# A change to a kernel

A Trainium2 kernel in raw Bass. Each change is traced through the code before it is run; then its result is given, and at the end why.

## The inputs

From the reference program:

~~~python
D_MODEL = 1024
BATCH = 1
SEQ = 512
DEPTH = 1
PLE_DIM = 256
M_HEADS = 4
M_HEAD_DIM = 128
M_WIDTH = M_HEADS * M_HEAD_DIM
M_CONV = 4
M_CHUNK = 64
DA_HEADS = 4
DA_HEAD_DIM = 64
DA_V_DIM = 2 * DA_HEAD_DIM
DA_QK_WIDTH = DA_HEADS * 2 * DA_HEAD_DIM
DA_WIDTH = DA_HEADS * DA_V_DIM
Q_BLOCK = 128
REL_BUCKETS = 32
REL_MAX_DIST = 128
D_FF = 2816
FFN_CONV = 3
N_BRANCHES = 2
EPS = 1e-6
NEG_BIG = -1e30
SPLITS = (M_WIDTH, M_WIDTH, M_WIDTH, M_WIDTH, M_HEADS, M_HEADS,
          DA_QK_WIDTH, DA_QK_WIDTH, DA_WIDTH, N_BRANCHES * D_MODEL)
IN_COLS = sum(SPLITS)
_first_inputs = first_inputs
DEPTH_2 = 2
N_MIXERS = 3
BLOCK = 128
NORM_EPS = 1e-6
SB_HEADS = 16
SB_HEAD_DIM = 64
SB_WIDTH = SB_HEADS * SB_HEAD_DIM
MLA_HEADS = 8
MLA_NOPE_DIM = 128
MLA_ROPE_DIM = 64
MLA_QK_DIM = MLA_NOPE_DIM + MLA_ROPE_DIM
MLA_V_DIM = 128
MLA_Q_RANK = 256
MLA_KV_RANK = 128
MLA_WIDTH = MLA_HEADS * MLA_V_DIM
ROPE_THETA = 10000.0
SWA_HEADS = 16
SWA_KV_HEADS = 4
SWA_HEAD_DIM = 64
H_A = 8
def setup_inputs(seed=0):
    out = dict(first_inputs(seed))
    for name, value in second_inputs(seed + 1).items():
        if name != "x":
            out[name + "_2"] = value
    for name, value in third_inputs(seed + 2).items():
        if name != "x":
            out[name + "_3"] = value
    return out
def setup_inputs(seed=0):
    import zlib
    import numpy as np
    out = dict(_drawn_inputs(seed))
    spreads = {}
    factors = {'m_conv_b': 7.518,
     'norm_ple_g': 8.0,
     'l0_norm_2': 8.0,
     'l1_norm_2': 8.0,
     'l1_q_a_norm_2': 8.0,
     'l1_kv_a_norm_2': 8.0,
     'l1_q_head_norm_2': 8.0,
     'l1_k_head_norm_2': 8.0,
     'norm_post_g_3': 23.424,
     'b_ada_3': 8.0,
     'norm_pre_g_3': 8.0,
     'sgu_ln_g_3': 6.527,
     'sgu_ln_b_3': 6.444,
     'sgu_b_3': 6.519,
     'fox_b_f_3': 3.939,
     'gnorm_a_g_3': 5.737,
     'gnorm_b_g_3': 5.94}
    for name, (base, spread) in spreads.items():
        noise = np.random.default_rng([zlib.crc32(name.encode()), seed]).standard_normal(out[name].shape)
        drawn = base * np.exp(spread * noise) if base else spread * noise
        out[name] = __import__('jax').numpy.asarray(drawn.astype(out[name].dtype))
    for name, factor in factors.items():
        out[name] = (out[name] * factor).astype(out[name].dtype)
    return out
~~~

## The kernel

This version passes the check below. Parts that the changes do not touch are left out, as marked.

~~~python
from contextlib import ExitStack
import numpy as np
import concourse.bass as bass
from concourse import mybir
F32 = mybir.dt.float32
F32R = mybir.dt.float32r
ALU = mybir.AluOpType
ACT = mybir.ActivationFunctionType
AX = mybir.AxisListType
P = 128
S = 512
D = 1024
DT = D // P
NQ = S // P
# ... lines 15 to 43 left out
def offsets(cols):
    at, out = 0, {}
    for name, n in cols.items():
        out[name] = at
        at += n
    return out, at
# ... lines 50 to 54 left out
G_PLE = G_FFN1 + 3 * CH
G_PGATE = G_PLE + 1
G_SBG = G_PGATE + 4
G_SBV, G_SBQK, G_OUT2 = G_SBG + 4, G_SBG + 8, G_SBG + 16
G_LAT = G_OUT2 + 4
# ... lines 60 to 66 stand in the diff
SHIFT_BANKS = ((2, 6), (4, 6, 7), (6, 7))
# ... lines 68 to 73 stand in the diff
NPANEL = G_FFN3 + 3 * CH
ARENA_N = 17472
def build(nc, x_in, p_in, par_in, con_in, hot_in, rows_in, sguw_in, w_in, ada_in, rel_tmp, out, stage):
    with ExitStack() as ctx:
        def sb(name, shape, dt=F32):
            return ctx.enter_context(nc.sbuf_tensor(name, shape, dt))
        sems = {}
        def sem(name):
            if name not in sems:
                sems[name] = ctx.enter_context(nc.semaphore(name))
            return sems[name]
        X = sb("X", [P, DT, S])
        HH = sb("HH", [P, DT, S], F32R)
        HL = sb("HL", [P, DT, S], F32R)
        YH = sb("YH", [P, DT, S], F32R)
        YL = sb("YL", [P, DT, S], F32R)
# ... lines 90 to 97 left out
        MOD = sb("MOD", [P, 72])
        COLS = sb("COLS", [P, 64])
        SHIFT = sb("SHIFT", [P, 48], F32R)
        ARENA = sb("ARENA", [P, ARENA_N])
        PS = ctx.enter_context(nc.psum_tensor("PS", [P, 8, S], F32))
# ... lines 103 to 111 left out
        LAT = 5
# ... lines 113 to 126 left out
        ACC2, FIRST, SQ, ACC1, NT, NRS = a(S), a(S), a.tiles(3), a(S), a.tiles(3), a(S)
# ... lines 128 to 149 left out
        GS, MIX, MT = a.tiles(4), a.tiles(8), a.tiles(2)
# ... lines 151 to 174 left out
        UG, VGT, FV = a.tiles(4), a.tiles(NQ, 512), a.tiles(NQ, 512)
# ... lines 176 to 183 left out
        def psb(b, rows=slice(0, P)):
            return PS[rows, b, :]
        @block.sync
        def _(sp):
            sp.dma_start(PAR[:, :], par_in).then_inc(sem("par_dma"), 16)
            sp.dma_start(WT[0][:, 0:PANEL // 2], w_in[0][:, 0:PANEL // 2]).then_inc(sem("w_dma0"), 16)
            for q in range(4):
                sp.dma_start(X[:, 2 * q:2 * q + 2, :], x_in[:, 2 * q:2 * q + 2, :]).then_inc(sem(f"x_dma{q}"), 16)
# ... lines 192 to 211 left out
            def store():
                for k in range(DT):
# ... lines 214 to 217 left out
                    sp.dma_start(out[:, k, :], X[:, k, :]).then_inc(sem("out_dma"), 16)
# ... lines 219 to 230 left out
        def _(pool):
# ... lines 232 to 244 left out
        def _(pe):
# ... lines 246 to 248 left out
            def open_panel(g):
                pe.wait_ge(sem("w_lo"), g + 1)
                return g
            def open_pieces(g):
                pe.wait_ge(sem("w_hi"), g + 1)
                opened.update(g=g, piece=0)
                return g
# ... lines 256 to 263 left out
            def take():
                t = tiles[0]
                tiles[0] += 1
                b = t % 2
                if t >= 2:
                    pe.wait_ge(sem(f"a_free{b}"), t // 2)
                return b
            def exact3(o, w, r, first, last, part=None):
                i0 = nc.tensor.matmul(o, w[0], r[0], start=first, stop=False, skip_group_check=True)
                if part and part[2]:
                    piece(part[0], part[1])
                nc.tensor.matmul(o, w[0], r[1], start=False, stop=False, skip_group_check=True)
                if part and not part[2]:
                    piece(part[0], part[1])
                i2 = nc.tensor.matmul(o, w[1], r[0], start=False, stop=last, skip_group_check=True)
                return i0, i2
            def wtile(s, kt, ncol, k, c0, c1, base=0):
                w = lambda t: t[s][:, base + k * ncol + c0:base + k * ncol + c1]
                return w(WH), w(WL)
            def used(g, i0):
                if not (isinstance(g, int) and g == 0):
                    i0.then_inc(sem("w_used"), 1)
            def feature_tiles(g, s, kt, ncol, rh, rl, cols, base=0, first_of_panel=True, bank=None, done="a_done"):
                for j, c in enumerate(cols):
                    b = take() if bank is None else bank(j)
                    for k in range(kt):
                        if kt == DT:
                            h_tile(k)
                        i0, i2 = exact3(psb(b), wtile(s, kt, ncol, k, c, c + P, base), (rh(k), rl(k)), k == 0, k == kt - 1,
# ... lines 293 to 295 left out
                    i2.then_inc(sem(done), 1)
            def token_tiles(g, s, kt, ncol, width, nt):
                per = S // width
                for t0 in range(0, NQ, per):
                    for c in range(0, ncol, width):
                        b = take()
                        for q in range(per):
                            tok = slice(P * (t0 + q), P * (t0 + q + 1))
                            for k in range(kt):
                                h_tile(k)
                                i0, i2 = exact3(PS[:, b, q * width:(q + 1) * width], (nt[0][:, k, tok], nt[1][:, k, tok]),
# ... lines 307 to 310 left out
                        i2.then_inc(sem("a_done"), 1)
            h_hi, h_lo = (lambda k: HH[:, k, :]), (lambda k: HL[:, k, :])
            y_hi, y_lo = (lambda k: YH[:, k, :]), (lambda k: YL[:, k, :])
            def square(k):
                pe.wait_ge(sem("sq_ready"), n["sq"] + k + 1)
                i = nc.tensor.matmul(psb(3), ONES, SQP[:, k, :], start=k == 0, stop=k == DT - 1, skip_group_check=True)
                if k == DT - 1:
                    i.then_inc(sem("ms_ready"), 1)
                    n["sq"] += DT
            def post_sum(bank, meanwhile):
                n["sq"] += DT
                n["acc"] += POST_ACC
                n["post"] = n.get("post", 0) + 1
                pe.wait_ge(sem("sq_acc"), n["acc"])
                for k in range(POST_ACC, DT):
                    if k > POST_ACC:
                        pe.wait_ge(sem("sq_ready"), n["sq"] - DT + k + 1)
                    part = SQ[:, (k - 1) % 3, :] if k > POST_ACC else ACC1
                    for t in range(NQ):
                        m = nc.tensor.matmul(PS[:, bank + t, 0:1], part[:, P * t:P * (t + 1)], ONES[:, 0:1], start=k == POST_ACC,
                                             stop=k == DT - 1, skip_group_check=True)
                m.then_inc(sem("ms_ready"), 1)
# ... lines 333 to 345 stand in the diff
                n["sq"] += DT
                n["acc"] += DT - 1
                if second:
                    pe.wait_ge(sem("sq_acc2"), DT - 1)
                    nc.tensor.matmul(psb(2), ONES, ACC2, start=True, stop=True)
# ... lines 351 to 355 left out
            def raw_tile(g, c, b, src=(HH, HL), ncol=256, opens=False, sums=None, last=False, shift=None, warm=0):
                s = g % 2
                if shift is not None:
                    shift_sums(g, c, *shift)
                keep_warm(psb(b), warm)
                for k in range(DT):
                    h_tile(k)
                    w = wtile(s, DT, ncol, k, c, c + P)
                    i0 = nc.tensor.matmul(psb(b), w[0], src[0][:, k, :], start=k == 0, stop=False, skip_group_check=True)
                    i1 = nc.tensor.matmul(psb(b), w[0], src[1][:, k, :], start=False, stop=False, skip_group_check=True)
                    piece(g, k * ncol + c + P)
                    i2 = nc.tensor.matmul(psb(b), w[1], src[0][:, k, :], start=False, stop=k == DT - 1, skip_group_check=True)
                    if opens and k == 0:
                        used(g, i0)
                    if last and k:
                        i1.then_inc(sem("raw_used"), 1)
                    if sums == "tiles":
                        if g == G_IF and k == 0:
                            pe.wait_ge(sem("ones_dma"), 16)
                        square(k)
                    if sums in ("one", "two") and k == 5:
                        norm_sum(sums == "two")
                i2.then_inc(sem("a_done"), 1)
# ... lines 379 to 382 left out
            def h_tile(k):
                if n["pending"]:
                    pe.wait_ge(sem("h_ready"), n["h"] + k + 1)
                    if k == DT - 1:
                        n["pending"] = False
                        n["h"] += DT
            def panel_h(g):
                open_pieces(g)
                feature_tiles(g, g % 2, 8, 256, h_hi, h_lo, (0, P))
            def v_panel(g):
                open_pieces(g)
                token_tiles(g, g % 2, 8, 256, 256, (HH, HL))
            def out_gemm(g0, src, ready):
                for g in range(g0, g0 + 4):
                    open_pieces(g)
                    for c in (0, P):
                        b = take()
                        for k in range(DT):
                            if g == g0 and c == 0:
                                pe.wait_ge(sem(ready), k + 1)
                            i0, i2 = exact3(psb(b), wtile(g % 2, 8, 256, k, c, c + P), (src[0][:, k, :], src[1][:, k, :]), k == 0, k == DT - 1,
# ... lines 404 to 406 left out
                        i2.then_inc(sem("a_done"), 1)
            def keep_warm(o, count):
                for _ in range(count):
                    nc.tensor.matmul(o, IDENT_R, CONR[:, 0:S], start=True, stop=True, skip_group_check=True)
            def out_step(g, src, ready, c, b, k):
                pe.wait_ge(sem(ready), k + 1)
                i0, i2 = exact3(psb(b), wtile(g % 2, 8, 256, k, c, c + P), (src[0][:, k, :], src[1][:, k, :]), k == 0, k == DT - 1)
                if c == 0 and k == 0:
                    used(g, i0)
                if k == DT - 1:
                    i2.then_inc(sem("a_done"), 1)
            def ahead_steps(g, c, b, k0, k1, frees=False):
                for k in range(k0, k1):
                    i0, i2 = exact3(psb(b), wtile(g % 2, 8, 256, k, c, c + P), (YH[:, k, :], YL[:, k, :]), k == 0, k == DT - 1,
# ... lines 421 to 423 left out
                if k1 == DT:
                    i2.then_inc(sem("ahead_done"), 1)
            fresh_h()
            open_panel(G_IF)
            raw_tile(G_IF, 0, take(), ncol=P, opens=True, sums="tiles")
# ... lines 429 to 472 left out
            def vd_tile(q, half):
# ... lines 474 to 477 left out
                for t in range(2):
                    tok = slice(P * (2 * half + t), P * (2 * half + t + 1))
                    for k in range(DT):
                        i0, i2 = exact3(PS[:, b, 256 * t:256 * t + 256], (HH[:, k, tok], HL[:, k, tok]), wtile(g % 2, 8, 256, k, 0, 256),
# ... lines 482 to 484 left out
                i2.then_inc(sem("a_done"), 1)
# ... lines 486 to 511 left out
            def da_panel(v):
# ... lines 513 to 516 left out
                for step in range(DA_STEPS[i], DA_STEPS[i + 1]):
# ... lines 518 to 522 left out
                    i0, i2 = exact3(psb(dq["b"]), wtile(g % 2, 8, 256, k, P * c, P * c + P), (h_hi(k), h_lo(k)), k == 0, k == DT - 1)
                    if step == 0:
                        used(g, i0)
                    if k == DT - 1:
                        i2.then_inc(sem("a_done"), 1)
            def da_score(v):
# ... lines 529 to 533 left out
                for c in range(2):
                    r = slice(64 * c, 64 * c + 64)
                    m = nc.tensor.matmul(PS[:, b + c, 0:w], QB_[r, h % 2, P * j:w], KB_[r, h % 2, 0:w], start=True, stop=False,
                                         skip_group_check=True)
                pe.wait_ge(sem("dbias_ready"), h + 1)
                o = 512 * (h % 2) + 384 - P * j
                for c in range(2):
                    for part in (LBH, LBL):
                        m = nc.tensor.matmul(PS[:, b + c, 0:w], FLIP_R, part[:, o:o + w], start=False, stop=part is LBL,
                                             skip_group_check=True)
# ... lines 544 to 554 left out
            def da_squares(h):
                b = take()
                pe.wait_ge(sem("dsq_ready"), h + 1)
                nc.tensor.matmul(psb(b), ONES, SQB_, start=True, stop=True).then_inc(sem("a_done"), 1)
            def merge_steps(mb, c, k0, k1):
# ... lines 560 to 563 left out
                for k in range(k0, k1):
                    i0, i2 = exact3(psb(mb[c]), wtile(G_MERGE % 2, 8, 256, k, c, c + P), (h_hi(k), h_lo(k)), k == 0, k == DT - 1,
# ... lines 566 to 568 left out
                if k1 == DT:
                    i2.then_inc(sem("a_done"), 1)
# ... lines 571 to 607 left out
            def ffn(g0, sums="one", shift=None, raws=2, src=(HH, HL)):
                t0 = tiles[0]
                def up(c, par_g):
                    raw = isinstance(c, int) and c == 0
                    for q in range(4):
# ... lines 613 to 621 left out
                            raw_tile(g, P * (q % 2), b, src, opens=q % 2 == 0 and (q > 0 or sums != "tiles"), sums=None if q else sums,
                                     last=src[0] is HH and q == raws - 1,
                                     shift=None if shift is None or (sums == "tiles" and not q) else (shift, SHIFT_BANKS[shift][q]),
                                     warm=WARM if sums == "tiles" and not q else 0)
# ... lines 626 to 628 left out
                        for k in range(8):
                            h_tile(k)
                            i0, i2 = exact3(psb(b), wtile(s, 8, 256, k, P * (q % 2), P * (q % 2) + P), (h_hi(k), h_lo(k)), k == 0, k == 7)
                            if q % 2 == 0 and k == 0:
                                used(g, i0)
                        i2.then_inc(sem("a_done"), 1)
                down0 = n.get("down", 0)
                b0 = (8 * CH + 4) * (down0 // CH)
                def down(c, s, last=False):
# ... lines 638 to 640 left out
                    for j in range(8):
                        b = 4 + j % 4
                        pe.wait_ge(sem("b_read"), b0 + 8 * c + j + 1)
                        for k in range(2):
                            i0, i2 = exact3(psb(b), wtile(s, 2, D, k, P * j, P * j + P), (YH[:, 4 * last + k, :], YL[:, 4 * last + k, :]), k == 0, k == 1)
                            if j == 0 and k == 0:
                                used(g, i0)
                        i2.then_inc(sem("b_done"), 1)
# ... lines 649 to 676 left out
            for p in range(SB_PAIRS):
                pe.wait_ge(sem("sqk_ready"), 2 * (p + 1))
                for i in (1, 3, 2, 0):
                    if p and i == 0:
                        pe.wait_ge(sem("so_read"), p)
                    for e in range(2):
                        b0, r = 2 + 3 * e, slice(64 * e, 64 * e + 64)
                        z = PSF[:, S * b0 + ZOFF[i]:S * b0 + ZOFF[i] + BLK[i]]
                        nc.tensor.matmul(z, SK_[r, p % 2, P * i:P * (i + 1)], SQ_[r, p % 2, P * i:S], start=i != 3, stop=False,
                                         skip_group_check=True)
# ... lines 687 to 715 left out
                if p < SB_PAIRS - 1:
                    for k in range(5, 8):
                        i0, i2 = exact3(psb(bk), wtile(g % 2, 8, 256, k, P, 2 * P), (h_hi(k), h_lo(k)), False, k == 7)
                    i2.then_inc(sem("a_done"), 1)
# ... lines 720 to 743 left out
            for k0, k1 in ((0, 2), (2, 3)):
# ... lines 745 to 747 left out
                m.then_inc(sem("a_done"), 1)
            for g in range(G_MLG + 1, G_MLG + 4):
                raw_panel(g)
            def mla_v(t0, t1):
                s = G_MLV % 2
                for t in range(t0, t1):
                    for c in range(2):
                        b = take()
                        i0, i2 = exact3(psb(b), (YH[:, LAT + 2, P * t:P * (t + 1)], YL[:, LAT + 2, P * t:P * (t + 1)]),
# ... lines 757 to 760 left out
                        i2.then_inc(sem("a_done"), 1)
# ... lines 762 to 771 left out
            def mla_sums(h):
# ... lines 773 to 778 left out
                m.then_inc(sem("a_done"), 1)
            def mla_spread(h):
                b = take()
                pe.wait_ge(sem("hdiag_ready"), h + 1)
                for t in range(NQ):
                    m = nc.tensor.matmul(PS[:, b, P * t:P * (t + 1)], ONES, RK[:, P * t:P * (t + 1)], start=True, stop=True,
                                         skip_group_check=True)
                m.then_inc(sem("a_done"), 1)
# ... lines 787 to 839 left out
                    mla_spread(h + 1)
            mla_values(n["att"] - 1)
            out_gemm(G_OUT3, (YH, YL), "mly_ready")
            ffn(G_FFN2, shift=0)
            def shift_ahead(g, m):
# ... lines 845 to 859 stand in the diff
            pe.wait_ge(sem("ln_ready"), NQ)
            pe.wait_ge(sem("sgw_ready"), 1)
            for q in range(4):
                b = take()
                for t in range(NQ):
                    for e in range(2):
                        hd = 2 * q + e
                        m = nc.tensor.matmul(PS[64 * e:64 * e + 64, b, P * t:P * (t + 1)], VGT[:, t, 64 * hd:64 * hd + 64], SGW[:, hd, :],
                                             start=True, stop=True, skip_group_check=True)
                m.then_inc(sem("a_done"), 1)
            fq = dict(b=0)
            def fox_panel(v):
# ... lines 872 to 874 left out
                g = G_FQK + p
                for step in range(FOX_STEPS[i], FOX_STEPS[i + 1]):
# ... lines 877 to 881 left out
                    i0, i2 = exact3(psb(fq["b"]), wtile(g % 2, 8, 256, k, P * c, P * c + P), (h_hi(k), h_lo(k)), k == 0, k == DT - 1)
                    if step == 0:
                        used(g, i0)
                    if k == DT - 1:
                        i2.then_inc(sem("a_done"), 1)
            def fox_score(v):
# ... lines 888 to 894 left out
                nc.tensor.matmul(o, LBH[:, S + w:S + w + 1].to_broadcast([P, P]), LBH[:, k], start=False, stop=False,
                                 skip_group_check=True)
                nc.tensor.matmul(o[:, q], IDENT_R, NEGM_R, start=False, stop=True, skip_group_check=True).then_inc(sem("s_ready"), 1)
# ... lines 898 to 917 left out
            for v in range(FOX_TILES):
# ... lines 919 to 922 left out
                if v == 6:
                    gate_sums(0, range(4), take()).then_inc(sem("a_done"), 1)
# ... lines 925 to 954 left out
            ffn(G_FFN3, sums="tiles", shift=2)
# ... lines 956 to 966 left out
        def _(act):
            n = dict(nt=0, ms=0, acc=0, ru=0, rr=0, att=0, x=0)
            tiles = [0]
            def f(o, i, fn, **kw):
                return nc.scalar.activation(o, i, fn, **kw)
# ... lines 972 to 976 left out
            def next_panel(g):
                if g + 1 < n_panels:
                    high(g + 1, (g + 1) % 2)
            def take():
                t = tiles[0]
                tiles[0] += 1
                act.wait_ge(sem("a_done"), t + 1)
                return t % 2
            def skip(k):
                tiles[0] += k
            def free(i, b):
                i.then_inc(sem(f"a_free{b}"), 1)
# ... lines 989 to 993 left out
            def square(src, k):
                if k >= 4:
                    act.wait_ge(sem("sq_acc"), n["acc"] + k - 3)
                f(SQ[:, (k - 1) % 3, :] if k else ACC1, src[:, k, :], ACT.Square).then_inc(sem("sq_ready"), 1)
# ... lines 998 to 1002 left out
            def squares(src, k0=0, k1=DT):
                for k in range(k0, k1):
                    fresh(k)
                    square(src, k)
            def raw(gain, k0=0, k1=DT, dst=HH):
                for k in range(k0, k1):
                    fresh(k)
                    f(dst[:, k, :], X[:, k, :], ACT.Copy, scale=gain(k)).then_inc(sem("hh_ready"), 1)
                    square(X, k)
# ... lines 1012 to 1021 stand in the diff
                f(COLS[:, 31:32], par("eps"), ACT.Sqrt)
            def root():
                act.wait_ge(sem("ms_ready"), n["ms"])
                f(NRS, psb(3), ACT.Sqrt, scale=1.0 / D, bias=par("eps")).then_inc(sem("root_ready"), 1)
            def take_raw():
                n["rr"] += 1
# ... lines 1028 to 1035 stand in the diff
                            act.wait_ge(sem("raw_used"), n["ru"] + k + 1)
                        else:
                            act.wait_ge(sem("a_done"), last + 1)
                    if shift is None:
                        i = nc.scalar.copy(HH[:, k, :], NT[:, k % 3, :])
                    else:
                        i = f(HH[:, k, :], NT[:, k % 3, :], ACT.Identity, bias=shift(k))
                    i.then_inc(sem("hh_ready"), 1)
                    if k == 5 and meanwhile:
                        meanwhile()
                n["nt"] += DT
                if last is not None:
                    n["ru"] += DT - 1
            def out_gemm(g0, gain, ahead=False):
# ... lines 1050 to 1059 left out
            def v_panel(g, dst, c0):
                next_panel(g)
                for q in range(2):
                    b = take()
                    free(nc.scalar.copy(dst[:, 2 * q:2 * q + 2, c0:c0 + 256], PS[:, b, :].rearrange("p (t n) -> p t n", t=2)), b)
            def gate_panel(g, dst, fn):
                next_panel(g)
                for q in range(2):
                    b = take()
                    free(f(dst[q], psb(b), fn), b)
# ... lines 1070 to 1072 left out
            for k in range(DT):
# ... lines 1074 to 1076 left out
                f(HH[:, k, :], X[:, k, :], ACT.Copy, scale=par("norm_mix", k)).then_inc(sem("hh_ready"), 1)
                f(SQP[:, k, :], X[:, k, :], ACT.Square).then_inc(sem("sq_ready"), 1)
# ... lines 1079 to 1093 left out
            f(LROW[4][0:4, :], LROW[4][0:4, :], ACT.Ln, bias=1.0).then_inc(sem("lf_ready"), 1)
# ... lines 1095 to 1156 left out
            def qk_copy(g, Q, K, w, name, scale=1.0):
                next_panel(g)
                for dst, sc in ((Q, scale), (K, 1.0)):
                    b = take()
                    f(dst[:, w % 2, :], psb(b), ACT.Copy, scale=sc).then_inc(sem(f"a_free{b}"), 1)
# ... lines 1162 to 1255 left out
            def ffn(g0, conv, shift=None, opened=False):
# ... lines 1257 to 1259 left out
                def mid(c):
                    for q in range(2):
                        if conv:
                            act.wait_ge(sem("cv_ready"), v0 + 2 * c + q + 1)
                            f(GE[:, q, :], CV[:, 2 + q, :], ACT.Gelu_apprx_tanh).then_inc(sem("ge_ready"), 1)
                        else:
                            act.wait_ge(sem("a_done"), t0 + 4 * c + q + 1)
# ... lines 1267 to 1327 left out
            def raw_final(k):
                fresh(k)
                f(YH[:, k, :], X[:, k, :], ACT.Copy, scale=COLS[:, 32 + k:33 + k]).then_inc(sem("hh_ready"), 1)
# ... lines 1331 to 1333 left out
                f(SQ2[:, (k - 1) % 2, :] if k else ACC2, X[:, k, :], ACT.Square, scale=par("norm_final", k)).then_inc(sem("sq_ready2"), 1)
# ... lines 1335 to 1349 left out
            f(NRS, NRS, ACT.Sqrt, scale=1.0 / D, bias=par("eps2")).then_inc(sem("root_ready"), 1)
            f(FIRST, psb(3), ACT.Sqrt, scale=1.0 / D, bias=par("eps")).then_inc(sem("first_ready"), 1)
# ... lines 1352 to 1365 left out
            for p in range(SB_PAIRS):
# ... lines 1367 to 1373 left out
                for e in range(2):
                    f(AZ[e], AZ[e], ACT.Ln, bias=1.0).then_inc(sem("sln_ready"), 1)
# ... lines 1376 to 1440 left out
            def mla_exp(v):
# ... lines 1442 to 1446 left out
                f(PB[:, v % 2, 0:P * (j + 1)], PS[:, 2 + v % 2, 0:P * (j + 1)], ACT.Exp, scale=COLS[:, c:c + 1],
                  bias=COLS[:, 16 + j:17 + j], accum_out=COLS[:, j:j + 1]).then_inc(sem("pe_exp"), 1)
# ... lines 1449 to 1459 left out
            for v in range(n["att"]):
# ... lines 1461 to 1464 left out
                if j == 1 and h + 1 < MLA_HEADS:
                    skip(1)
# ... lines 1467 to 1472 left out
                act.wait_ge(sem("ptr_ready"), v + 1)
                nc.scalar.copy(PT[:, v % 2, 0:P * (j + 1)], PS[:, 4 + v % 2, 0:P * (j + 1)]).then_inc(sem("pt_ready"), 1)
                if j == 0 and h + 1 < MLA_HEADS:
                    mla_root(h + 1)
            out_gemm(G_OUT3, lambda k: MOD[:, 8 + k:9 + k])
# ... lines 1478 to 1494 stand in the diff
            act.wait_ge(sem("fz_ready"), 1)
            f(NCUM[0:8, :], NCUM[0:8, :], ACT.Exp, scale=-1.0)
            act.drain()
            f(NCUM[0:8, :], NCUM[0:8, :], ACT.Ln, bias=1.0).then_inc(sem("fl_ready"), 1)
            for q in range(2):
                if q:
                    next_panel(G_VG + 1)
                for e in range(2):
                    b = take()
# ... lines 1504 to 1511 stand in the diff
                v_panel(G_FV + q, FV, 256 * q)
            qk_copy(G_FQK, FQ, FK, 0, "fqk_ready")
            skip(4)
            def fox_panel(v):
                p, i = (v + 1) // 8 + 1, (v + 1) % 8
                if p >= FOX_HEADS // 2:
                    return
                if i == 0:
                    next_panel(G_FQK + p)
# ... lines 1521 to 1525 left out
            def fox_exp(v):
# ... lines 1527 to 1529 left out
                f(PB_[:, v % 2, 0:P * (j + 1)], PS[:, 2 + v % 2, 0:P * (j + 1)], ACT.Exp, scale=FOX_D ** -0.5,
                  bias=COLS[:, 16 + j:17 + j], accum_out=COLS[:, j:j + 1]).then_inc(sem("pe_exp"), 1)
# ... lines 1532 to 1565 left out
            for k in range(4):
                act.wait_ge(sem("gn_ready"), k + 1)
                nc.scalar.copy(YH[:, 4 + k, :], YB[:, k, :]).then_inc(sem("gh_ready"), 1)
# ... lines 1569 to 1583 left out
            for k in range(LAST):
                act.wait_ge(sem("last_added"), k + 1)
                nc.scalar.copy(X[:, k, :], psb(LAST_BANKS[k])).then_inc(sem("x_added"), 1)
        @block.vector
        def _(dve):
# ... lines 1589 to 1591 left out
            def take():
                t = tiles[0]
                tiles[0] += 1
                dve.wait_ge(sem("a_done"), t + 1)
                return t % 2
            def skip(k):
                tiles[0] += k
            def free(i, b):
                i.then_inc(sem(f"a_free{b}"), 1)
# ... lines 1601 to 1605 left out
            def scale(name=True):
                b = take()
                i = tt(psb(b), psb(b), NRS, ALU.mult)
                if name:
                    i.then_inc(sem("raw_ready"), 1)
                return b
            def raw_lo(k, gain, dst=(HH, HL)):
                dve.wait_ge(sem("hh_ready"), n["hh"] + k + 1)
                stt(out=dst[1][:, k, :], in0=X[:, k, :], scalar=gain(k), in1=dst[0][:, k, :].bitcast(F32),
                    op0=ALU.mult, op1=ALU.subtract).then_inc(sem("h_ready"), 1)
            def accumulate(k):
                dve.wait_ge(sem("sq_ready"), n["sq"] + k + 1)
                if k:
                    tt(ACC1, ACC1, SQ[:, (k - 1) % 3, :], ALU.add).then_inc(sem("sq_acc"), 1)
            def normalise(gain, shift=None, meanwhile=None):
                for k in range(DT + 2):
                    if k < DT:
                        if k >= 3:
                            dve.drain()
                        stt(out=NT[:, k % 3, :], in0=X[:, k, :], scalar=gain(k), in1=NRS, op0=ALU.mult, op1=ALU.mult)\
                            .then_inc(sem("nt_ready"), 1)
                    if k >= 2:
                        j = k - 2
                        dve.wait_ge(sem("hh_ready"), n["hh"] + j + 1)
                        hh = HH[:, j, :].bitcast(F32)
                        if shift is None:
                            i = tt(HL[:, j, :], NT[:, j % 3, :], hh, ALU.subtract)
                        else:
                            i = stt(out=HL[:, j, :], in0=NT[:, j % 3, :], scalar=shift(j), in1=hh, op0=ALU.add, op1=ALU.subtract)
                        i.then_inc(sem("h_ready"), 1)
                        if j == 3 and meanwhile:
                            meanwhile()
                n["hh"] += DT
            def new():
                dve.drain().then_inc(sem("x_new"), 1)
            def split(src, k, done=None):
# ... lines 1642 to 1644 left out
                if done:
                    i.then_inc(sem(done), 1)
# ... lines 1647 to 1727 left out
            def m_arg(h):
                dve.wait_ge(sem("mb_ready"), h + 1)
                for i in range(NQ):
                    ts(ARG[h % 2][:, OFF[i]:OFF[i] + BLK[i]], PS[:, 2, P * i:S], COLS[:, 32 + 4 * i + h:33 + 4 * i + h], 0.0,
                       ALU.add, ALU.min).then_inc(sem("arg_ready"), 1)
# ... lines 1733 to 1829 left out
            def da_scale(v):
# ... lines 1831 to 1841 left out
                stt(out=AJ[:, j % 2, 0:w], in0=SS[:, p + 1, 0:w], scalar=r1, in1=AJ[:, j % 2, 0:w],
                    op0=ALU.mult, op1=ALU.add).then_inc(sem("aj_ready"), 1)
# ... lines 1844 to 1880 left out
            def mix_split(k):
                nc.vector.tensor_copy(HH[:, k, :], MIX[:, k, :])
                dve.drain()
                tt(HL[:, k, :], MIX[:, k, :], HH[:, k, :].bitcast(F32), ALU.subtract).then_inc(sem("mix_ready"), 1)
# ... lines 1885 to 1918 left out
            def ffn(gain, shift, conv_on, dst, m=0):
# ... lines 1920 to 1926 left out
                def raw_gate(q):
                    dve.wait_ge(sem("a_done"), t0 + q + 1)
# ... lines 1929 to 1931 left out
                    tt(psb(b), psb(b), NRS, ALU.mult).then_inc(sem("raw_ready"), 1)
                def up(c, q0=0, q1=4):
                    if conv_on:
                        for q in range(q0, q1):
                            b = (t0 + q) % 2
                            dve.wait_ge(sem("a_done"), t0 + 4 * c + q + 1)
# ... lines 1938 to 1945 left out
                    else:
                        dve.drain()
                        for q in range(2):
                            dve.wait_ge(sem("a_done"), t0 + 4 * c + 2 + q + 1)
# ... lines 1950 to 1969 left out
                def down(c, last=False, early=False):
                    after = (lambda k: par("norm_ple", k)) if conv_on else None
                    for j in range(8):
                        dve.wait_ge(sem("b_done"), 8 * (down0 + c) + j + 1)
                        tt(dst[:, j, :], psb(4 + j % 4), dst[:, j, :], ALU.add).then_inc(sem("b_read"), 1)
# ... lines 1975 to 2024 left out
            def accumulate2(k):
                dve.wait_ge(sem("sq_ready2"), k + 1)
                if k:
                    tt(ACC2, ACC2, SQ2[:, (k - 1) % 2, :], ALU.add).then_inc(sem("sq_acc2"), 1)
# ... lines 2029 to 2032 left out
            for k in range(8):
# ... lines 2034 to 2037 left out
                tt(X[:, k, :], X[:, k, :], PSG[:, k % 2, :], ALU.add).then_inc(sem("pg_used"), 1)
# ... lines 2039 to 2080 left out
            i.then_inc(sem("shift_ready"), 1)
# ... lines 2082 to 2145 left out
            def mla_squares(h):
                tt(SQR[0:64, 0:3:2, :], SQR[0:64, 0:3:2, :], SQR[0:64, 1:4:2, :], ALU.add).then_inc(sem("hc_ready"), 1)
# ... lines 2148 to 2176 left out
            def mla_out(h, ahead):
# ... lines 2178 to 2184 left out
                if h >= 0:
                    dve.drain()
                    tt(YL[:, h, :], LG[:, h, :], YH[:, h, :].bitcast(F32), ALU.subtract).then_inc(sem("mly_ready"), 1)
# ... lines 2188 to 2199 left out
            for v in range(NQ * MLA_HEADS):
# ... lines 2201 to 2208 left out
                if j == 2 and h + 2 < MLA_HEADS:
                    skip(2)
# ... lines 2211 to 2217 left out
            add_out(lambda k: MOD[:, 8 + k:9 + k])
            def mod(s, kind):
                return lambda k: MOD[:, 24 * s + 8 * kind + k:24 * s + 8 * kind + k + 1]
            def post_factor():
                n["root"] += 1
                n["post"] = n.get("post", 0) + 1
                dve.wait_ge(sem("root_ready"), n["root"])
                nc.vector.reciprocal(COLS[:, 44:48], COLS[:, 40:44])
                dve.drain()
# ... lines 2227 to 2239 stand in the diff
                        dve.drain().then_inc(sem("x_new"), 1)
                n["hh"] += DT
                n["sq"] += DT
            def last_post(s):
                post_factor()
                for k in range(DT):
                    i = stt(out=ACC[:, k, :], in0=ACC[:, k, :], scalar=mod(s, 2)(k), in1=psb(5), op0=ALU.mult, op1=ALU.mult)
                    if k < LAST:
                        i.then_inc(sem("last_norm"), 1)
                    else:
# ... lines 2250 to 2269 stand in the diff
            nc.vector.memset(YB[0:8, 0, :], 1.0)
            dve.wait_ge(sem("fl_ready"), 1)
            dve.drain()
            tt(z, z, NCUM[0:8, :], ALU.subtract)
            dve.drain()
            nc.vector.tensor_tensor_scan(NCUM[0:8, :], YB[0:8, 0, :], z, 0.0, ALU.mult, ALU.add)
# ... lines 2276 to 2280 left out
            tt(LBH[:, S:S + 8], CON[:, ident:ident + 8], CON[:, ident + 32:ident + 40], ALU.add)
# ... lines 2282 to 2301 left out
            for t in range(NQ):
                ts(VGT[:, t, :], VGT[:, t, :], STAT[:, 24 + 2 * t:25 + 2 * t], STAT[:, 44 + t:45 + t], ALU.subtract, ALU.mult)
            dve.drain()
            for t in range(NQ):
                tt(VGT[:, t, :], VGT[:, t, :], LNB[:, 0, :], ALU.mult)
# ... lines 2307 to 2313 stand in the diff
                free(tt(YA[:, q, :].rearrange("p (t i) -> p t i", t=NQ), PS[:, b, :].rearrange("p (t i) -> p t i", t=NQ), bias, ALU.add), b)
            dve.wait_ge(sem("ug_ready"), 1)
            dve.drain()
            for q in range(4):
                i = tt(YA[:, q, :], YA[:, q, :], UG[:, q, :], ALU.mult)
            dve.drain().then_inc(sem("ya_ready"), 1)
            def fox_softmax(v):
                j = v % NQ
                dve.wait_ge(sem("s_ready"), n["att"] + v + 1)
                nc.vector.tensor_reduce(COLS[:, 20 + j:21 + j], PS[:, 2 + v % 2, 0:P * (j + 1)], AX.X, ALU.max)
# ... lines 2324 to 2353 left out
            for k in range(5):
# ... lines 2355 to 2357 left out
                if k:
                    dve.wait_ge(sem("gh_ready"), k)
                    dve.drain()
                    tt(YL[:, 3 + k, :], YB[:, k - 1, :], YH[:, 3 + k, :].bitcast(F32), ALU.subtract).then_inc(sem("gy_ready"), 1)
# ... lines 2362 to 2377 left out
def pack(w, groups):
    kt = w.shape[0] // P
    out = np.zeros((len(groups), P, PANEL), np.float32)
    for n, cols in enumerate(groups):
        sub = np.zeros((kt, P, len(cols)), np.float32)
        keep = cols >= 0
        sub[:, :, keep] = w[:, cols[keep]].reshape(kt, P, -1)
        out[n, :, :kt * len(cols)] = sub.transpose(1, 0, 2).reshape(P, -1)
    return out
def cols(*spans):
    return np.concatenate([np.arange(a, b) if a >= 0 else np.full(b, -1) for a, b in spans])
def runs(start, width, count, step=None):
    return [cols((start + i * (step or width), start + i * (step or width) + width)) for i in range(count)]
# ... lines 2391 to 2395 left out
def weight_stream(a):
    out = []
    w = a["w_in"]
    q0, k0, v0, o0, i0, f0, dq, dk, dv, ga = np.cumsum([0, 512, 512, 512, 512, 4, 4, 512, 512, 512])
# ... lines 2400 to 2421 left out
    out += list(pack(w, [cols((0, 256)), cols((Q_RANK, c2), (c2, c3), (c2 + 32, c3), (c2, c2 + 32))]))
    out += list(pack(w, runs(c3, 256, 4)))
    ukv, uq = a["l1_w_ukv_2"], a["l1_w_uq_2"]
    vp = pack(ukv, [cols(*[(256 * h + P, 256 * h + 256) for h in range(MLA_HEADS)])])
    qp = pack(uq, [cols((MLA_QK * h, MLA_QK * h + MLA_QK), (MLA_QK * h + 160, MLA_QK * h + 192), (MLA_QK * h + 128, MLA_QK * h + 160))
                   for h in range(MLA_HEADS)])
    kp = pack(ukv, [cols((256 * h, 256 * h + P)) for h in range(MLA_HEADS)])
    for h in range(MLA_HEADS):
        out.append(np.concatenate([qp[h][:, :512], kp[h][:, :PANEL - 512]], 1))
        if h == 0:
            out += list(vp)
    out += list(pack(a["l1_w_out_2"], runs(0, 256, 4)))
    def swiglu(k):
        wg, wu = (pack(a[name][0, k], runs(0, 256, CH)) for name in ("ffn_w_gate_3", "ffn_w_up_3"))
        first = [x for c in range(CH) for x in (wg[c], wu[c])]
# ... lines 2437 to 2444 stand in the diff
    assert len(out) == NPANEL, (len(out), NPANEL)
    return np.stack(out)
def param_table(a):
    t = np.zeros((P, NPAR), np.float32)
    def put(name, v):
# ... lines 2450 to 2456 left out
    put("pre", a["norm_pre_g_3"]); put("post", a["norm_post_g_3"]); put("gn_a", a["gnorm_a_g_3"]); put("gn_b", a["gnorm_b_g_3"])
# ... lines 2458 to 2528 left out
~~~

## The check

Each version is built for the chip and then run in the instruction-level simulator with its race detector on. The run must end, and the outputs must be finite and agree with the reference within bounds. A version can fail by a data race, a semaphore race, a deadlock, NaN or inf, wrong values, a read of memory that it has not written, or a refusal by the build. The simulator fills memory that was never written with NaN and refuses most reads of bytes that still belong to an earlier tile. The race detector takes semaphore waits and drains, with what follows from them, as order. Queue order serves between TensorE's matmuls and transposes, except in the row-tile case below; on another engine it does not order a compute instruction's write after an earlier compute instruction's read, whatever the distance. It also counts as data races, when nothing orders them, two engines on one PSUM bank and 32-partition quadrant, reads included; two matmuls from different row tiles of one tiling mode into one bank and quadrant; and two Pool instructions in which different Q7 cores both read or both write the same 16 partitions, the cores being counted from each operand's start partition. A wait on an engine's compute instruction covers its earlier compute instructions. Most reads of SBUF or PSUM bytes last written under another tensor's name are refused, padding included.

## Change 1, to the kernel above

~~~diff
--- before.py
+++ after.py
@@ -60,7 +60,7 @@
 G_MLG, G_MLH, G_MLV, G_OUT3 = G_LAT + 2, G_LAT + 6, G_LAT + 7, G_LAT + 15
 G_FFN2 = G_OUT3 + 4
 G_FF = G_FFN2 + 3 * CH
-G_U, G_VG, G_FV, G_FQK, G_OUT4 = (G_FF + 1, G_FF + 4), G_FF + 2, G_FF + 5, G_FF + 7, G_FF + 11
+G_U, G_VG, G_FV, G_FQK, G_OUT4 = (G_FF + 1, G_FF + 2), G_FF + 3, G_FF + 5, G_FF + 7, G_FF + 11
 FOX_TILES = FOX_HEADS * NQ
 DA_TILES = DA_HEADS * NQ
 DA_STEPS = (0, 5, 10, 16, 16)
@@ -68,6 +68,7 @@
 POST_ACC = 4
 LAST, LAST_BANKS = 5, (4, 6, 0, 1, 7)
 WARM = 8
+U_BANKS, U_SHIFTS = (2, 5), ((6, 0), (7, 0), (7, 2), (6, 2))
 M_V = P + 1
 FOX_STEPS = (0, 3, 6, 8, 10, 12, 14, 16)
 G_FFN3 = G_OUT4 + 4
@@ -333,13 +334,12 @@
                 meanwhile()
                 pe.wait_ge(sem("diag_ready"), n["post"])
                 nc.tensor.matmul(psb(5), ONES, NRS, start=True, stop=True).then_inc(sem("nrow_ready"), 1)
-            def shift_sums(g, c, m, o, opens=False):
+            def shift_sums(g, c, m, o, opens=False, ncol=256, at=0):
                 pe.wait_ge(sem("shift_ready"), 1)
                 for k in range(DT):
-                    w, v = wtile(g % 2, DT, 256, k, c, c + P) if g != G_FF else wtile(g % 2, DT, P, k, c, c + P), \
-                        SHIFT[:, 16 * m + 2 * k:16 * m + 2 * k + 2]
-                    i0 = nc.tensor.matmul(PS[:, o, 0:2], w[0], v, start=k == 0, stop=False, skip_group_check=True)
-                    nc.tensor.matmul(PS[:, o, 0:2], w[1], v, start=False, stop=k == DT - 1, skip_group_check=True)
+                    w, v = wtile(g % 2, DT, ncol, k, c, c + P), SHIFT[:, 16 * m + 2 * k:16 * m + 2 * k + 2]
+                    i0 = nc.tensor.matmul(PS[:, o, at:at + 2], w[0], v, start=k == 0, stop=False, skip_group_check=True)
+                    nc.tensor.matmul(PS[:, o, at:at + 2], w[1], v, start=False, stop=k == DT - 1, skip_group_check=True)
                     if opens and k == 0:
                         used(g, i0)
             def norm_sum(second=False):
@@ -845,15 +845,49 @@
                 open_panel(g)
                 shift_sums(g, 0, m, SHIFT_BANKS[m][0], opens=True)
             post_sum(0, lambda: shift_ahead(G_FF, 1))
+            def shift_u(q, g, c, ncol=256):
+                shift_sums(g, c, 1, U_SHIFTS[q][0], ncol=ncol, at=U_SHIFTS[q][1])
+            def u_tile(g, c, b, ncol=256, opens=False, done="u_done"):
+                for k in range(DT):
+                    i0, i2 = exact3(psb(b), wtile(g % 2, DT, ncol, k, c, c + P), (y_hi(k), y_lo(k)), k == 0, k == DT - 1)
+                    if opens and k == 0:
+                        used(g, i0)
+                i2.then_inc(sem(done), 1)
+            def token_panel(g):
+                open_pieces(g)
+                b = take(), take()
+                for k in range(DT):
+                    h_tile(k)
+                    for t in range(NQ):
+                        tok = slice(P * t, P * t + P)
+                        i0, i2 = exact3(PS[:, b[t // 2], 256 * (t % 2):256 * (t % 2) + 256], (HH[:, k, tok], HL[:, k, tok]),
+                                        wtile(g % 2, DT, 256, k, 0, 256), k == 0 and t % 2 == 0, k == DT - 1, (g, 256 * k + 256, True))
+                        if k == 0 and t == 0:
+                            used(g, i0)
+                        if k == DT - 1 and t % 2:
+                            i2.then_inc(sem("a_done"), 1)
+            shift_u(0, G_FF, P)
             fresh_h()
-            raw_tile(G_FF, 0, take(), ncol=P, sums="tiles", warm=WARM)
+            fb = take(), take()
+            keep_warm(psb(fb[0]), WARM // 2)
+            for k in range(DT):
+                h_tile(k)
+                for e in range(2):
+                    _, i2 = exact3(psb(fb[e]), wtile(G_FF % 2, DT, 256, k, P * e, P * e + P), (y_hi(k), y_lo(k)), k == 0, k == DT - 1)
+                    if k == DT - 1:
+                        i2.then_inc(sem("a_done"), 1)
+                square(k)
             g = open_panel(G_U[0])
-            raw_tile(g, 0, take(), opens=True, shift=(1, SHIFT_BANKS[1][1]))
-            raw_tile(g, P, take(), last=True, shift=(1, SHIFT_BANKS[1][2]))
+            shift_u(1, g, 0)
+            u_tile(g, 0, U_BANKS[0], opens=True)
+            shift_u(2, g, P)
+            u_tile(g, P, U_BANKS[1])
+            g = open_panel(G_U[1])
+            shift_u(3, g, 0, P)
+            u_tile(g, 0, take(), P, opens=True, done="a_done")
             fresh_h()
-            for g in (G_VG, G_VG + 1):
-                v_panel(g)
-            panel_h(G_U[1])
+            token_panel(G_VG)
+            v_panel(G_VG + 1)
             for g in (G_FV, G_FV + 1):
                 v_panel(g)
             panel_h(G_FQK)
@@ -1012,10 +1046,10 @@
             def post_root(bank):
                 act.wait_ge(sem("ms_ready"), n["ms"])
                 f(COLS[:, 40:44], PS[:, bank:bank + NQ, 0], ACT.Sqrt, scale=1.0 / D, bias=par("eps")).then_inc(sem("root_ready"), 1)
-            def raw_after_post(gain):
+            def raw_after_post(gain, dst=HH):
                 for k in range(DT):
                     fresh(k)
-                    f(HH[:, k, :], X[:, k, :], ACT.Copy, scale=gain(k)).then_inc(sem("hh_ready"), 1)
+                    f(dst[:, k, :], X[:, k, :], ACT.Copy, scale=gain(k)).then_inc(sem("hh_ready"), 1)
                     f(SQP[:, k, :], X[:, k, :], ACT.Square).then_inc(sem("sq_ready"), 1)
                 settle(acc=0)
             def sqrt_ahead():
@@ -1028,8 +1062,10 @@
                 tiles[0] += 1
                 act.wait_ge(sem("raw_ready"), n["rr"])
                 return (tiles[0] - 1) % 2
-            def normalise(shift=None, last=None, meanwhile=None):
+            def normalise(shift=None, last=None, meanwhile=None, early=None):
                 for k in range(DT):
+                    if k == 3 and early:
+                        early()
                     act.wait_ge(sem("nt_ready"), n["nt"] + k + 1)
                     if last is not None:
                         if k < DT - 1:
@@ -1478,17 +1514,22 @@
             ffn(G_FFN2, False, lambda k: MOD[:, k:k + 1])
             post_root(0)
             next_panel(G_FF)
-            raw_after_post(lambda k: MOD[:, 32 + k:33 + k])
+            raw_after_post(lambda k: MOD[:, 32 + k:33 + k], YH)
             root()
             skip(1)
             next_panel(G_U[0])
+            def u_gate(q, b):
+                return f(UG[:, q, :], psb(b), ACT.Gelu_apprx_tanh, bias=COLS[:, 24 + q:25 + q])
             b = take_raw()
-            free(f(UG[:, 0, :], psb(b), ACT.Gelu_apprx_tanh, bias=COLS[:, 28:29]), b)
-            def u_last():
-                b = take_raw()
-                free(f(UG[:, 1, :], psb(b), ACT.Gelu_apprx_tanh, bias=COLS[:, 29:30]), b)
-                next_panel(G_VG)
-            normalise(lambda k: MOD[:, 24 + k:25 + k], last=tiles[0], meanwhile=u_last)
+            free(u_gate(0, b), b)
+            normalise(lambda k: MOD[:, 24 + k:25 + k], early=lambda: next_panel(G_U[1]))
+            for q in (1, 2):
+                act.wait_ge(sem("u_raw"), q)
+                u_gate(q, U_BANKS[q - 1])
+            b = take_raw()
+            free(u_gate(3, b), b)
+            act.drain().then_inc(sem("ug_ready"), 1)
+            next_panel(G_VG)
             act.dma_start(LNB, rows_in[:, 0:1024].rearrange("p (k n) -> p k n", k=2)).then_inc(sem("rows_dma"), 16)
             act.dma_start(SGB, rows_in[:, 1024:1536].rearrange("p (q i) -> p q i", q=4)).then_inc(sem("rows_dma"), 16)
             act.dma_start(SGW, sguw_in).then_inc(sem("rows_dma"), 16)
@@ -1504,8 +1545,6 @@
                     free(f(VGT[:, 2 * e:2 * e + 2, 256 * q:256 * q + 256], PS[:, b, :].rearrange("p (t n) -> p t n", t=2),
                            ACT.Gelu_apprx_tanh), b)
             act.drain().then_inc(sem("vg_ready"), 1)
-            gate_panel(G_U[1], [UG[:, 2, :], UG[:, 3, :]], ACT.Gelu_apprx_tanh)
-            act.drain().then_inc(sem("ug_ready"), 1)
             act.wait_ge(sem("lv_ready"), 1)
             f(STAT[:, 40:44], STAT[:, 40:44], ACT.Sqrt, bias=par("eps")).then_inc(sem("lr_ready"), 1)
             for q in range(2):
@@ -2227,13 +2266,13 @@
                 tt(NRS.rearrange("p (t n) -> p t n", t=NQ), IDENT.unsqueeze(1).to_broadcast([P, NQ, P]),
                    COLS[:, 44:48].unsqueeze(2).to_broadcast([P, NQ, P]), ALU.mult).then_inc(sem("diag_ready"), 1)
                 dve.wait_ge(sem("nrow_ready"), n["post"])
-            def post(s, gain):
+            def post(s, gain, dst=(HH, HL)):
                 post_factor()
                 for k in range(DT + 2):
                     if k < DT:
                         stt(out=NT[:, k % 3, :], in0=ACC[:, k, :], scalar=mod(s, 2)(k), in1=psb(5), op0=ALU.mult, op1=ALU.mult)
                     if k >= 2:
-                        raw_lo(k - 2, gain)
+                        raw_lo(k - 2, gain, dst)
                     if k < DT:
                         dve.drain()
                         tt(X[:, k, :], X[:, k, :], NT[:, k % 3, :], ALU.add)
@@ -2250,20 +2289,24 @@
                         dve.drain()
                         tt(X[:, k, :], X[:, k, :], ACC[:, k, :], ALU.add).then_inc(sem("x_final"), 1)
             ffn(mod(0, 1), mod(0, 0), False, ACC)
-            post(0, mod(1, 1))
+            post(0, mod(1, 1), (YH, YL))
             root()
             b = scale(False)
             nc.vector.tensor_reduce(COLS[:, 30:31], PS[:, SHIFT_BANKS[1][0], 0:2], AX.X, ALU.add)
             dve.drain()
             z = YB[0:8, 1, :]
             free(ts(z, PS[0:8, b, :], COLS[0:8, 30:31], par("fox_bf", 0, slice(0, 8)), ALU.add, ALU.add), b)
-            def raw_u(q):
-                b = take()
-                nc.vector.tensor_reduce(COLS[:, 28 + q:29 + q], PS[:, SHIFT_BANKS[1][q + 1], 0:2], AX.X, ALU.add)
-                dve.drain()
-                tt(psb(b), psb(b), NRS, ALU.mult).then_inc(sem("raw_ready"), 1)
-            raw_u(0)
-            normalise(mod(1, 1), mod(1, 0), meanwhile=lambda: raw_u(1))
+            def raw_u(q, b, done="raw_ready"):
+                o, at = U_SHIFTS[q]
+                nc.vector.tensor_reduce(COLS[:, 24 + q:25 + q], PS[:, o, at:at + 2], AX.X, ALU.add)
+                dve.drain()
+                tt(psb(b), psb(b), NRS, ALU.mult).then_inc(sem(done), 1)
+            raw_u(0, take())
+            normalise(mod(1, 1), mod(1, 0))
+            for q in (1, 2):
+                dve.wait_ge(sem("u_done"), q)
+                raw_u(q, U_BANKS[q - 1], "u_raw")
+            raw_u(3, take())
             dve.drain()
             log_sigmoid_begin(z, NCUM[0:8, :], "fz_ready")
             ts(z, z, 0.0, None, ALU.min)
@@ -2307,7 +2350,7 @@
             dve.drain()
             for t in range(NQ):
                 tt(VGT[:, t, :], VGT[:, t, :], LNB[:, 1, :], ALU.add).then_inc(sem("ln_ready"), 1)
-            skip(2 + 4 + 2)
+            skip(4 + 2)
             for q in range(4):
                 b = take()
                 bias = SGB[:, q, :].unsqueeze(1).to_broadcast([P, NQ, P])
@@ -2437,8 +2480,9 @@
         return ffn_panels(first, rows2(a["ffn_w_down_3"][0, k]), CH)
     out += swiglu(0)
     w = a["w_in_3"]
-    out += list(pack(w, [cols((2560, 2568), (-1, 120))]))
-    out += list(pack(w, runs(0, 256, 1) + runs(512, 256, 2) + runs(256, 256, 1) + runs(2048, 256, 2)))
+    out += list(pack(w, [cols((2560, 2568), (-1, 120), (0, P)), cols((P, 3 * P))]))
+    out += list(pack(w, [cols((3 * P, 4 * P))]))
+    out += list(pack(w, runs(512, 256, 2) + runs(2048, 256, 2)))
     out += list(pack(w, [cols((1024 + P * p, 1024 + P * p + P), (1536 + P * p, 1536 + P * p + P)) for p in range(4)]))
     out += list(pack(a["w_out_3"], runs(0, 256, 4)))
     out += swiglu(1)
~~~

### Trace

1. The hunks, in order.
 - Constants: `G_U=(G_FF+1, G_FF+2)`, `G_VG=G_FF+3`; G_FV, G_FQK and G_OUT4 stay.
 - `U_BANKS=(2,5)`, `U_SHIFTS=((6,0),(7,0),(7,2),(6,2))`.
 - PE `shift_sums`: gains `ncol` and `at`; it loses the G_FF special case.
 - PE main: `shift_u`, `u_tile`, `token_panel`; G_FF gives two interleaved tiles from YH/YL; u tiles 1 and 2 go to banks 2 and 5; u tile 3 takes an a-bank; VG moves before nothing but FV.
 - ACT: `raw_after_post` into YH, `normalise(early=...)`, four `u_gate` calls, COLS 24..27, waits on `u_raw`; `gate_panel(G_U[1])` is removed and `ug_ready` moves.
 - DVE: `post` into YH/YL; `raw_u` over U_SHIFTS, `u_done`, `u_raw`; the skip shrinks by 2.
 - Host: G_FF carries 8+120+128 columns, then 256, then 128, then VG and FV.

2. Panel count. Old: 1+1+2+1+2 = 7 before FQK. New: 1+1+1+2+2 = 7. NPANEL holds. Column strides: G_FF is 256 wide and is read with 256 by `shift_ahead`, `shift_u(0, G_FF, P)` and the loop. G_U[0] is 256 wide, c=0 and P. G_U[1] is 128 wide, read with ncol=P in both calls. Values match u columns 0..511.

3. Tile counts, with T the index of the first G_FF tile. PE: T (fox f), T+1 (u0), T+2 (u3), then T+3..T+6 (VG). ACT: `skip(1)`, `take_raw` (T+1), `take_raw` (T+2), then four takes. DVE: `scale` (T), `raw_u(0, take())` (T+1), `raw_u(3, take())` (T+2). The two tiles of the old `gate_panel` are gone, hence `skip(4 + 2)`. `raw_ready` gets two increments from these, matching two `take_raw`; `u_raw` and `u_done` are separate. The counts agree.

4. `token_panel`. Start is set only at k=0 with t even: t=0 clears its bank, and t=1 finds bits clear in columns 256..511 and overwrites, as the Trainium skill's PSUM page allows for disjoint columns of one bank. `a_done` comes at k=7 for t=1 and t=3; ACT copies token pairs e=0 and e=1 from those banks. The moving operand is the weight, so WL is first read by the second matmul, and `part[2]` True places `piece` before it. Correct.

5. Panel supply. ACT: `next_panel(G_FF)`, `next_panel(G_U[0])`, early `next_panel(G_U[1])`, `next_panel(G_VG)`, then `next_panel(G_VG+1)` at q=1, then `v_panel(G_FV)`. One each. `used` fires once for G_FF (`shift_ahead`), G_U[0], G_U[1] (both `opens=True`) and VG. The body of `high` is left out; its slot reuse can only be protected by `w_used`.

6. Does the early call deadlock? At ACT k=3 it converts G_VG into the slot of G_U[0], so it needs the first u_tile matmul of G_U[1]. That needs `take()` for T+2, whose bank was freed by the DVE `free(ts(z, ...))` before DVE normalise. `w_lo` for G_U[1] comes from the earlier `next_panel(G_U[0])`. No cycle. `token_panel` takes T+3 (bank freed by `u_gate(0)`) and T+4 (bank freed by `u_gate(3)`), and ACT asks for `next_panel(G_VG)` only after that free. No cycle.

7. YH and YL. The last readers were the FFN2 down matmuls, before `post_sum`; ACT waited `ms_ready` in `post_root`, and DVE waited `nrow_ready`. HH is no longer read by the raw tiles, so dropping `last=` is right, and `raw_used` is raised by nobody and awaited by nobody here.

8. Banks 2 and 5. Bank 5 is read by DVE in `post` up to k=7; `h_ready` from `raw_lo(6)` and `raw_lo(7)` follows those reads, and PE waits for it in `h_tile(7)` before any `u_tile`. Bank 2 was read by `post_root`, before `diag_ready`. Both closed.

9. Bank 7. PE: `shift_u(1)` writes columns 0:2, `u_tile` raises `u_done` 1, then `shift_u(2)` writes columns 2:4 of the same bank. Can DVE `raw_u(1)` read bank 7 after `u_done` 1 while `shift_u(2)` runs? DVE first finishes `normalise`, which needs `hh_ready` for tile 3 and later; ACT gives that after the early `next_panel(G_U[1])`, hence after the first matmul of `u_tile` for G_U[1], which is behind `shift_u(2)` and `shift_u(3)` on the PE. So those writes precede `raw_u(1)`, `raw_u(2)` and `raw_u(3)`. The start flag at (7,2) clears bits, not the data at 0:2. Closed.

10. Bank 6. PE: `shift_u(0)` writes (6,0:2) and `shift_u(3, g, 0, P)` writes (6,2:4). DVE `raw_u(0, take())` reads `PS[:, 6, 0:2]` before its normalise. What holds `shift_u(3)` until that read is over?
 - PE between the G_FF tiles and `shift_u(3)` has `open_panel(G_U[0])`, two `shift_u`, two `u_tile` and `open_panel(G_U[1])`. There is no `take()`; the one for T+2 is evaluated in the call after `shift_u(3)`, and the bank it waits for is freed before `raw_u(0)` anyway.
 - `open_panel(G_U[1])` waits `w_lo`. The high part of that panel is made in ACT `next_panel(G_U[0])`, placed before `b = take_raw()`, the first ACT wait on `raw_u(0)`. ACT before it waited `ms_ready` and the weight semaphores only.
 - The low part's producer is in left-out lines; the printed DVE code between `post` and `normalise` makes none, so it does not sit behind `raw_u(0)` on DVE.
 - The early call sits after `take_raw`, but it makes G_VG, which `shift_u(3)` does not need.
 So no printed wait leads from `raw_u(0)`'s reduce to `shift_u(3)`.

11. Is the opposite order given instead? `raw_u(0)` waits `a_done` T+2, raised by the G_FF loop and before `shift_u(3)`. No. The PE write and the DVE read of bank 6, all four quadrants, are unordered. The Trainium skill's PSUM page says different columns of one bank and quadrant still collide. In time two u tiles of 24 matmuls each lie between them, so values would likely be right, but the detector asks for an ordering.

12. Remaining places. COLS 24..27 have no printed conflicting user here; the arena layout around UG is left out. `fb[1]`'s bank was last read by `post_root`, before `diag_ready`. Fox bank 4 is read once and not reused here.

13. Weighing. Counts, panels and values hold, and bank 7 is protected by the early panel call. Bank 6 has the same reuse but lies on the wrong side of that protection: `shift_u(3)` against the `tensor_reduce` of `raw_u(0)`. The forecast is a PSUM bank race, with a remaining doubt over a hidden wait in the weight pipeline.

Verdict before the run: it fails with a data race (chance of passing: 32 in 100).

### Result

The version failed with a data race.

~~~text
PsumBankConflict: PSUM bank conflict (core 0): PE WRITE(PS) and the earlier DVE READ(PS) both use PSUM bank 6, partitions 0-31, and nothing orders them: the earlier instruction is DVE instruction #1438 and engine PE is only synchronized with DVE instructions through #1433.
Prior Instruction I-14615 : DVE TensorReduce wait:S[a_done]>=286 out=[dt.float32@COLS_set+24:[[64, 128], [1, 1]]] in=[dt.float32@PS_set+3072:[[4096, 128], [1, 2]]] op=AluOpType.add axis=AxisListType.X 
Current Instruction I-7389 :  PE Matmult wait:S[shift_ready]>=1 out=[dt.float32@PS_set+3074:[[4096, 128], [1, 2]]] in=[dt.float32r@SHIFT_set+16:[[48, 128], [1, 2]], dt.float32r@WH1_set:[[2048, 128], [1, 128]]] start_tensor_calc=True stop_tensor_calc=False tile_size=(128, 128) tile_position=(0, 0) 
~~~

## Trying a fix

Step 10: DVE #1438 is the `tensor_reduce` in `raw_u(0)`, into `COLS_set+24`; I-7389, at `PS_set+3074`, is the first matmul of `shift_u(3)`. PE knows DVE only through #1433. Bank 7, whose reads come after the early panel call, can hold shift 3 too.

~~~diff
--- before.py
+++ after.py
@@ -69,5 +69,5 @@
 LAST, LAST_BANKS = 5, (4, 6, 0, 1, 7)
 WARM = 8
-U_BANKS, U_SHIFTS = (2, 5), ((6, 0), (7, 0), (7, 2), (6, 2))
+U_BANKS, U_SHIFTS = (2, 5), ((6, 0), (7, 0), (7, 2), (7, 4))
 M_V = P + 1
 FOX_STEPS = (0, 3, 6, 8, 10, 12, 14, 16)
~~~

Bank 6 then has one writer, `shift_u(0)`, finished before `raw_u(0)` reads it. `shift_u(3)` writes columns 4:6 of bank 7 ahead of the `w_used` matmul on which the early `next_panel(G_U[1])` likely waits; DVE reads bank 7 only after `normalise`. No count or deadlock path changes. The doubt is that hidden wait in `high`, and a second fault in left-out lines, such as the arena or COLS 24 to 27. Chance of passing: 77 in 100.

The patched version passed the check.

The pass confirms that `shift_u(3)` in bank 7 is ordered against every read there; it was not run on a chip. The patch cures the fault without a new wait and gives up nothing printed. That order was a guess at `high`; its body is still unseen. "Bank 6 then has one writer" and "DVE reads bank 7 only after `normalise`" hold among the u sums alone: with `b = 4 + j % 4` the FFN also writes banks 6 and 7, and DVE reads them there through `psb(4 + j % 4)`.

## Why change 1 failed

The deciding rule, that two engines on one PSUM bank and quadrant need an order whatever the columns, is in the check and in the Trainium skill's PSUM page. Before the change `SHIFT_BANKS[1]` = (4, 6, 7) gave each sum its own bank.

Such an overlap raises `PSUM_COLLISION`. Two u tiles of 24 matmuls stand on the PE between the `a_done` that releases `raw_u(0)` and `shift_u(3)`, so actual overlap on a chip is unlikely but not excluded (not run).

The trace in hindsight. The forecast before the run was right, and steps 10 and 11 decided it. One overstatement, in step 10: ACT "waited `ms_ready` and the weight semaphores only"; `raw_after_post` also calls `fresh(k)`, whose body is left out. It precedes `raw_u(0)`'s release and changes nothing.

Step 9's ordering of bank 7, and steps 5 and 6, rest on the left-out body of `high`. The patched version leans on step 9's path for one more sum, and its pass bears that order out. Step 10's view of the low weight part also rested on left-out lines; the message settles that no hidden wait ordered the pair.

To carry over. When small sums share a PSUM bank and 32-partition quadrant, even at different columns, trace for each later PE write which wait puts it after another engine's read of the earlier sum, or make the first read of that bank wait until its last write is done.
